# A change to a kernel

A Trainium2 kernel in raw Bass. Each change is traced through the code before it is run; then its result is given, and at the end why.

## The inputs

From the reference program:

~~~python
D_MODEL = 1024
BATCH = 1
SEQ = 512
DEPTH = 1
D_MIX = D_MODEL
DA_HEADS = 4
DA_HEAD_DIM = 64
DA_VAL_DIM = 2 * DA_HEAD_DIM
DA_QK = DA_HEADS * 2 * DA_HEAD_DIM
DA_WIDTH = DA_HEADS * DA_VAL_DIM
ML_HEADS = 4
ML_HEAD_DIM = (D_MIX - DA_WIDTH) // ML_HEADS
ML_WIDTH = ML_HEADS * ML_HEAD_DIM
ML_CONV = 4
ML_CHUNK = 64
IN_SPLITS = (DA_QK, DA_QK, DA_WIDTH, ML_WIDTH, ML_WIDTH, ML_WIDTH, ML_WIDTH, ML_HEADS, ML_HEADS)
N_IN = sum(IN_SPLITS)
MEM_LEN = 256
X_HEADS = 4
X_HEAD_DIM = D_MODEL // X_HEADS
N_GROUPS = 4
EXPERTS_PER_GROUP = 8
N_EXPERTS = N_GROUPS * EXPERTS_PER_GROUP
TOP_K = 2
D_EXPERT = 512
MOE_BLOCK = 128
Q_BLOCK = 128
ROPE_THETA = 10000.0
EPS = 1e-6
DEPTH_2 = 2
D_CONV = 512
CONV_WIDTH = 31
N_HEADS = 8
D_HEAD_OUT = 64
D_ATTN = N_HEADS * D_HEAD_OUT
D_MIX_2 = D_CONV + D_ATTN
Q_LORA = 256
KV_LORA = 128
N_IDX_HEADS = 8
D_IDX = 64
TOPK_MAX = 256
N_BUCKETS = 32
MAX_DISTANCE = 128
D_IN_PROJ = sum(SPLIT_SIZES)
_drawn_inputs = setup_inputs
def setup_inputs(seed=0):
    out = dict(first_inputs(seed))
    for name, value in second_inputs(seed + 1).items():
        if name != "x":
            out[name + "_2"] = value
    return out
def setup_inputs(seed=0):
    import zlib
    import numpy as np
    out = dict(_drawn_inputs(seed))
    spreads = {}
    factors = {'ml_conv_b': 3.072,
     'ml_norm_g': 3.132,
     'norm_x_g': 4.985,
     'norm_mem_g': 5.74,
     'b_router_group': 11.576,
     'b_router_expert': 5.286,
     'conv_b_2': 3.305,
     'conv_ln_b_2': 4.816,
     'q_norm_g_2': 3.356}
    for name, (base, spread) in spreads.items():
        noise = np.random.default_rng([zlib.crc32(name.encode()), seed]).standard_normal(out[name].shape)
        drawn = base * np.exp(spread * noise) if base else spread * noise
        out[name] = jnp.asarray(drawn.astype(out[name].dtype))
    for name, factor in factors.items():
        out[name] = (out[name] * factor).astype(out[name].dtype)
    return out
~~~

## The kernel

This version passes the check below. Parts that the changes do not touch are left out, as marked.

~~~python
import math
from contextlib import ExitStack
import numpy as np
import concourse.bass as bass
from concourse import mybir
F32 = mybir.dt.float32
U32 = mybir.dt.uint32
ALU = mybir.AluOpType
ACT = mybir.ActivationFunctionType
AX = mybir.AxisListType
T = 512
D = 1024
EPS = 1e-6
BIG = -1.0e30
TAKEN = -3.0e38
SLOTS = 5
NE = 32
CAP = 512
BLK = 64
NX = 15
def layout(fields):
    at, n = {}, 0
    for name, w in fields:
        at[name] = (n, w)
        n += w
    return at, n
CONSTS = [
    ("ident", 128), ("flip", 128), ("causal", 128), ("causalT", 128), ("ones", 128), ("swap", 128),
    ("before", 128), ("iota8", 8), ("iota32", 32), ("slotid", 8), ("high", 1), ("half", 1),
    ("cos", 512), ("sin", 512), ("sel4", 512), ("bucket", 384), ("pad", 128),
]
PARAMS = [
    ("gmix", 8), ("gx", 8), ("gmem", 8), ("subln", 1), ("lam", 256), ("mconvw", 32), ("mconvb", 8),
    ("mgate", 8), ("mnorm", 4), ("brout", 36), ("relb", 8), ("c", 8), ("rel31", 8),
] + [(n + str(l), w) for l in range(2) for n, w in (
    ("gpre", 8), ("bshift", 8), ("bscale", 8), ("convw", 124), ("convb", 4), ("lng", 4), ("lnb", 4),
    ("qg", 2), ("kvg", 1))]
C_AT, C_N = layout(CONSTS)
P_AT, P_N = layout(PARAMS)
class Queue:
    def __init__(self, eng, sem, serial):
        self.eng = eng
        self.sem = sem
        self.serial = serial
        self.n = 0
        self.seen = {}
    def wait(self, toks):
        for t in toks:
            if t is None:
                continue
            if isinstance(t, list):
                self.wait(t)
                continue
            sem, v = t
            if self.seen.get(sem.name, 0) < v:
                self.seen[sem.name] = v
                self.eng.wait_ge(sem, v)
    def __call__(self, fn, *toks, own=None):
        self.wait(toks)
        if (self.serial if own is None else own) and self.n:
            self.wait([(self.sem, self.n)])
        self.n += 1
        fn(self.eng).then_inc(self.sem, 1)
        return (self.sem, self.n)
    def plain(self, fn, *toks):
        self.wait(toks)
        fn(self.eng)
    def dma(self, fn, sem, count, *toks):
        self.wait(toks)
        if self.n:
            self.wait([(self.sem, self.n)]) if self.serial else None
        count[0] += 16
        fn(self.eng).then_inc(sem, 16)
        return (sem, count[0])
    def now(self):
        return (self.sem, self.n) if self.n else None
class Banks:
    def __init__(self, tiles):
        self.tiles = tiles
        self.free = [None] * len(tiles)
        self.held = [False] * len(tiles)
        self.at = 0
    def get(self):
        assert not all(self.held)
        i = self.at % len(self.tiles)
        while self.held[i]:
            self.at += 1
            i = self.at % len(self.tiles)
        self.at += 1
        self.held[i] = True
        return i, self.tiles[i], self.free[i]
    def release(self, i, tok):
        self.free[i] = tok
        self.held[i] = False
def build(nc, a, out, stop=None, dbg=None):
    ctx = ExitStack()
    with ctx:
        def sem(name):
            return ctx.enter_context(nc.semaphore(name))
        nfree = 53000
        arena = ctx.enter_context(nc.sbuf_tensor("arena", [128, nfree], F32))
        banks = Banks([ctx.enter_context(nc.psum_tensor(f"bank{i}", [128, 512], F32)) for i in range(8)])
        top = [0]
        def region(n):
            at = top[0]
            top[0] += n
            assert top[0] <= nfree, top[0]
            return at
        def view(at, *shape):
            n = 1
            for s in shape:
                n *= s
            v = arena[:, at:at + n]
            if len(shape) == 2:
                v = v.rearrange("p (a b) -> p a b", a=shape[0])
            elif len(shape) == 3:
                v = v.rearrange("p (a b c) -> p a b c", a=shape[0], b=shape[1])
            return v
        h3_d = nc.dram_tensor("h3_rows", [T, D], F32).ap()
        y_d = nc.dram_tensor("y_rows", [2 * T, D], F32).ap()
        tab_d = nc.dram_tensor("slot_rows", [(NE + 1) * CAP, 1], U32).ap()
        u_d = nc.dram_tensor("bias_rows", [8, 384], F32).ap()
        PE = Queue(nc.tensor, sem("pe"), False)
        V = Queue(nc.vector, sem("dve"), True)
        A = Queue(nc.scalar, sem("act"), True)
        G = Queue(nc.gpsimd, sem("pool"), True)
        SP = Queue(nc.sync, sem("sp"), False)
# ... lines 128 to 132 left out
        def fetch(src, *shape):
            s = ring_next[0] % SLOTS
            ring_next[0] += 1
            dst = view(ring_at + s * 4096, *shape)
            tok = SP.dma(lambda e: e.dma_start(dst, src), ring_sem[s], ring_n[s], ring_free[s])
            return dst, tok, s
        def borrow():
            s = ring_next[0] % SLOTS
            ring_next[0] += 1
            return ring_at + s * 4096, ring_free[s], s
        def done_with(slot, tok):
            ring_free[slot] = tok
        def rows(w, k, n):
            return w.rearrange("(p k) n -> p k n", k=k)
# ... lines 147 to 155 left out
        def C(name, lo=0, hi=None):
            at, w = C_AT[name]
            return cst[:, at + lo:at + (w if hi is None else hi)]
        def P(name, lo=0, hi=None):
            at, w = P_AT[name]
            return prm[:, at + lo:at + (w if hi is None else hi)]
        ident = C("ident")
        X = view(region(4096), 4, 1024)
# ... lines 164 to 167 left out
        HT = view(HT_at, 8, 512)
        MOD = view(region(32), 4, 8)
        CACT = view(region(8), 8)
# ... lines 171 to 174 left out
        def small(n):
            if small_next[0] + n > 600:
                small_next[0] = 0
            at = small_next[0]
            small_next[0] += n
            return sm[:, at:at + n]
# ... lines 181 to 184 left out
        def fence():
            return [PE.now(), V.now(), A.now(), G.now()]
        turn = [0]
        def evac(dst, src, *toks, eng=None):
            turn[0] += 1
            if eng is None:
                eng = "av"[turn[0] % 2]
            if eng == "v":
                return V(lambda e: e.tensor_copy(dst, src), *toks, own=False)
            return A(lambda e: e.copy(dst, src), *toks, own=False)
        def rsqrt(dst, src, scale, tok):
            n = dst.shape[1]
            t = V(lambda e: e.tensor_scalar(dst, src, scale, EPS, ALU.mult, ALU.add), tok)
            return G(lambda e: e.tensor_tensor(dst, dst, C("half").broadcast_to([128, n]), ALU.pow), t)
        def dump(name, ap, *toks):
            if dbg is not None and name in dbg:
                t = SP.dma(lambda e: e.dma_start(dbg[name], ap), s_out, n_out, *fence())
                for q in (PE, V, A, G):
                    q.wait([t])
        def norm_rows(src, nt, junk, xn, tok, free):
            ss = small(nt)
            for t in range(nt):
                tt = A(lambda e, t=t: e.activation(junk, src[:, t, :], ACT.Square, accum_out=ss[:, t:t + 1]),
                       tok, free)
            r = small(nt)
            tt = rsqrt(r, ss, 1.0 / D, tt)
            for t in range(nt):
                tt = V(lambda e, t=t: e.tensor_scalar(xn[:, t, :], src[:, t, :], r[:, t:t + 1], None, ALU.mult),
                       tt, free, own=False)
            return tt
        def to_features(xn, nt, dst, scale, bias, tok, free):
# ... lines 216 to 235 left out
            return toks
        def PE_t(o, i, idn, *toks, last=True):
            if last:
                return PE(lambda e: e.transpose(o, i, idn), *toks)
            PE.plain(lambda e: e.transpose(o, i, idn), *toks)
        def mm(o, pairs, *toks, first=True, end=True, signal=True):
            PE.wait(toks)
            n = len(pairs)
            for j, (l, r) in enumerate(pairs):
                f = lambda e, j=j, l=l, r=r: e.matmul(o, l, r, start=(first and j == 0), stop=(end and j == n - 1))
                if j == n - 1 and signal:
                    return PE(f)
                PE.plain(f)
        def pipelined(steps, pace=1, between=None):
            live = []
            for s in [x for st in steps for x in [st] + [None] * (pace - 1)] + [None] * 16:
                if s is not None:
                    live.insert(0, s)
                for g in list(live):
                    if next(g, g) is g:
                        live.remove(g)
                if between is not None:
                    between()
            assert not live
        def chains(*lists):
            n = max(len(c) for c in lists)
            last = [None] * len(lists)
            for i in range(n):
                for j, c in enumerate(lists):
                    for fn in c[i * len(c) // n:(i + 1) * len(c) // n]:
                        last[j] = V(fn, last[j], own=last[j] is None)
            return V.now()
        GG = [view(c_at + C_AT["cos"][0] + l * 1024, 1024) for l in range(2)]
# ... lines 269 to 271 left out
        mod_free = [None]
        def modulate(l, part, n, acc, *toks):
            w, tw, sl = fetch(rows(a[f"w_ada{l}"], 8, 3072)[:, :, part * 1024 + n * 512:part * 1024 + n * 512 + 512], 8, 512)
            V(lambda e: e.tensor_scalar(acc, w[:, 0, :], CACT[:, 0:1], None, ALU.mult), tw, t_cact, mod_free[0], list(toks))
            for k in range(1, 8):
                tv = V(lambda e: e.scalar_tensor_tensor(out=acc, in0=w[:, k, :], scalar=CACT[:, k:k + 1], in1=acc,
                                                        op0=ALU.mult, op1=ALU.add))
            done_with(sl, tv)
            return tv
        def modulated(l, part, acc, tv):
            i, b, bt = banks.get()
            av = acc.rearrange("p (q k) -> p k q", k=8)
            PE.wait([tv, bt])
            for k in range(8):
                tp = mm(b[:, k:k + 1], [(av[:, k, :], C("ones", 0, 1))], signal=(k == 7))
# ... lines 287 to 295 left out
        def gate_columns(l, n, acc, bg, bp, tv, tb, t_free):
            i, b, bt = banks.get()
            tp = mm(b[:, :], [(C("ones"), acc)], tv, bt)
            mod_free[0] = tp
            V(lambda e: e.tensor_tensor(bg, bg, b[:, :], ALU.add), tp, tb)
            tv = V(lambda e: e.tensor_tensor(GG[l][:, n * 512:(n + 1) * 512], bg, bp, ALU.mult), t_free)
            banks.release(i, tv)
            return tv
        xn_at = base
        XN = view(xn_at, 4, 1024)
# ... lines 306 to 308 left out
        for q in range(4):
            ta = A(lambda e: e.activation(junk, X[:, q, :], ACT.Square, accum_out=x_ss[:, q:q + 1]), t_x[q])
            tr = rsqrt(x_ss[:, q:q + 1], x_ss[:, q:q + 1], 1.0 / D, [ta, t_c])
            t.append(V(lambda e: e.tensor_scalar(XN[:, q, :], X[:, q, :], x_ss[:, q:q + 1], None, ALU.mult), tr,
                       own=False))
        s_c2 = sem("s_c2")
        t_c2 = A.dma(lambda e: e.dma_start(cst[:, c_first:], a["consts"][:, c_first:]), s_c2, [0])
        th = to_features(XN, 4, HT, P("gmix"), None, [t, t_c], None)
        dump("hT", HT, th)
        bar = fence()
        top[0] = base
        QT = view(region(2048), 4, 512)
        KT = view(region(2048), 4, 512)
        VV = view(region(2048), 4, 512)
        MQ = view(region(2048), 4, 512)
        MK = view(region(2048), 4, 512)
        MV = view(region(4 * 4 * 129), 4, 4, 129)
        MO = view(region(2048), 4, 512)
        GT = view(region(32), 4, 8)
        scr = top[0]
        w_in = rows(a["w_in"], 8, 3592)
        macc = view(nfree - 600 - 1024, 1024)
        mods = [(l, part, n) for l in range(2) for part in range(2) for n in range(2)]
        mod_last = []
        def next_mod():
            if mod_last:
                modulated(*mod_last.pop())
            if mods:
                l, part, n = mods.pop(0)
                tv = modulate(l, part, n, macc[:, n * 512:(n + 1) * 512], bar)
                if n == 1:
                    mod_last.append((l, part, macc, tv))
        raw_at = region(2 * 512)
        rt_at = region(2 * 512)
        for qi, dst in ((0, QT), (1, KT)):
            w, tw, sl = fetch(w_in[:, :, qi * 512:(qi + 1) * 512], 8, 512)
            for f in range(4):
                i, b, bt = banks.get()
                tp = mm(b[:, :], [(w[:, k, f * 128:(f + 1) * 128], HT[:, k, :]) for k in range(8)], tw, th, bt)
                j = (qi * 4 + f) % 2
                raw = view(raw_at + j * 512, 512)
                tmp = view(rt_at + j * 512, 512)
                te = A(lambda e, raw=raw, b=b, qi=qi: e.activation(raw, b[:, :], ACT.Copy, scale=0.125 if qi == 0 else 1.0),
                       tp, bar, V.now())
                banks.release(i, te)
# ... lines 354 to 364 left out
        def token_major(w, tw, act, put, *toks):
            for t in range(4):
                i, b, bt = banks.get()
                tp = mm(b[:, :], [(act[:, k, t * 128:(t + 1) * 128], w[:, k, :]) for k in range(8)], tw, bt, *toks)
                banks.release(i, put(t, b, tp))
            return tp
        w, tw, sl = fetch(w_in[:, :, 1024:1536], 8, 512)
        tp = token_major(w, tw, HT, lambda t, b, tp: evac(VV[:, t, :], b[:, :], tp, bar))
# ... lines 373 to 381 left out
        last = [None, None]
        for qi, dst in ((0, MQ), (1, MK)):
            w, tw, sl = fetch(w_in[:, :, 1536 + qi * 512:2048 + qi * 512], 8, 512)
            for f in range(4):
# ... lines 386 to 394 left out
                for j in range(1, 4):
                    tv = V(lambda e, g=g, j=j, pz=pz, ac=ac: e.scalar_tensor_tensor(
                        out=ac, in0=pz[:, 1 + j:513 + j], scalar=cw[:, g * 4 + j:g * 4 + j + 1], in1=ac,
                        op0=ALU.mult, op1=ALU.add))
                last[g % 2] = tv
                t_mqk = A(lambda e, ac=ac, f=f, dst=dst: e.activation(dst[:, f, :], ac, ACT.Silu), tv, bar)
                last[g % 2] = t_mqk if g < 8 else last[g % 2]
            done_with(sl, tp)
            next_mod()
        dump("MQ", MQ)
        dump("MK", MK)
        w, tw, sl = fetch(w_in[:, :, 2560:3072], 8, 512)
        t_one = V(lambda e: e.memset(MV[:, :, :, 128:129], 1.0), bar)
        tp = token_major(w, tw, HT, lambda t, b, tp: evac(
            MV[:, t, :, 0:128], b[:, :].rearrange("p (h e) -> p h e", h=4), tp, bar))
        done_with(sl, tp)
        next_mod()
        w, tw, sl = fetch(w_in[:, :, 3072:3584], 8, 512)
        tp = token_major(w, tw, HT, lambda t, b, tp: A(
            lambda e: e.activation(MO[:, t, :], b[:, :], ACT.Sigmoid), tp, bar))
        done_with(sl, tp)
        next_mod()
        w, tw, sl = fetch(w_in[:, :, 3584:3592], 8, 8)
        i, b, bt = banks.get()
        for t in range(4):
            tp = mm(b[:, t * 8:t * 8 + 8], [(HT[:, k, t * 128:(t + 1) * 128], w[:, k, :]) for k in range(8)], tw, bt)
        done_with(sl, tp)
        t_g = V(lambda e: e.tensor_tensor(GT, b[:, 0:32].rearrange("p (t g) -> p t g", t=4),
                                          P("mgate").unsqueeze(1).broadcast_to([128, 4, 8]), ALU.add), tp, bar)
        banks.release(i, t_g)
        next_mod()
        next_mod()
        assert not mods and not mod_last
        bar = fence()
        lam = P("lam")
        lt = small(128)
        ls = small(2)
        nlam = small(1)
        V(lambda e: e.tensor_tensor(lt.rearrange("p (a b) -> p a b", a=2),
                                    lam.rearrange("p (a c b) -> p a c b", a=2, c=2)[:, :, 0, :],
                                    lam.rearrange("p (a c b) -> p a c b", a=2, c=2)[:, :, 1, :], ALU.mult), t_c)
        t = V(lambda e: e.tensor_reduce(ls, lt.rearrange("p (a b) -> p a b", a=2), AX.X, ALU.add))
        le = small(2)
        t = A(lambda e: e.activation(le, ls, ACT.Exp), t)
        V(lambda e: e.tensor_tensor(nlam, le[:, 1:2], le[:, 0:1], ALU.subtract), t)
        V(lambda e: e.tensor_scalar(nlam, nlam, -(0.8 - 0.6 * math.exp(0.0)), None, ALU.add))
        gp_at, gp_free, gp_slot = borrow()
        gp = [view(gp_at + j * 512, 512)[0:4, :] for j in range(6)]
        gi, gf, g0, g1, g2, g3 = gp
        for part, dst in ((0, gi), (1, gf)):
            i, b, bt = banks.get()
            for t in range(4):
                tp = PE_t(b[0:4, t * 128:(t + 1) * 128], GT[:, t, 4 * part:4 * part + 4], ident, t_g, bt,
                          last=(t == 3))
            tv = V(lambda e: e.tensor_copy(dst, b[0:4, :]), tp, gp_free)
            banks.release(i, tv)
        V(lambda e: e.tensor_scalar(g0, gf, -1.0, None, ALU.mult))
        t = V(lambda e: e.tensor_tensor(g0, g0, gf, ALU.max))
        A(lambda e: e.activation(g0, g0, ACT.Exp, scale=-1.0), t)
        t = A(lambda e: e.activation(g0, g0, ACT.Ln, bias=1.0))
        V(lambda e: e.scalar_tensor_tensor(out=g1, in0=gf, scalar=0.0, in1=g0, op0=ALU.min, op1=ALU.subtract), t)
        V(lambda e: e.memset(g2, 0.0))
        V(lambda e: e.tensor_tensor_scan(g0, g1, g2, 0.0, ALU.add, ALU.add))
        V(lambda e: e.tensor_tensor(g1, gi, g0, ALU.subtract))
        V(lambda e: e.tensor_tensor_scan(g2, g1, g1, 0.0, ALU.max, ALU.max))
        V(lambda e: e.tensor_tensor(g3, g0, g2, ALU.add))
        t = V(lambda e: e.tensor_scalar(g2, g2, -1.0, None, ALU.mult))
        tg = A(lambda e: e.activation(g3, g3, ACT.Exp, scale=-1.0), t)
        Y = view(HT_at, 4, 1024)
        top[0] = scr
# ... lines 465 to 468 left out
        ST = view(region(128), 8, 16)
        out_bank = {}
        def da_step(h, t):
            nk = (t + 1) * 128
            st = ST[:, (h * 4 + t) % 8, :]
            bs = [banks.get() for _ in range(2)]
            PE.wait([t_qk, bs[0][2], bs[1][2]])
            for m in range(2):
                tp = mm(bs[m][1][:, 0:nk], [(QT[64 * m:64 * m + 64, h, t * 128:(t + 1) * 128],
# ... lines 478 to 518 left out
        bar = fence()
        KX = view(base + 8192, 8, 256)
        VX = view(base + 10240, 2, 1024)
        M = view(base + 2048, 2, 1024)
# ... lines 523 to 526 left out
        i, b, bt = banks.get()
# ... lines 528 to 531 left out
        GS = small(32)
# ... lines 533 to 535 left out
        YM = Y[:, :, 512:1024]
# ... lines 537 to 542 left out
        DN = view(region(64), 8, 8)
        em = GS[:, 16:32].rearrange("p (t h) -> p t h", t=4)
        def ml_head(h):
# ... lines 546 to 548 left out
            NB, NBM = nb[:, 0:512], nb[:, 512:1024]
# ... lines 550 to 598 left out
        bar = fence()
# ... lines 600 to 622 left out
        SQ = view(base, 4, 512)
        s4 = small(16)
        r4 = small(16)
        def per_head(yv, s):
            return V(lambda e: e.tensor_reduce(s, yv.rearrange("p t (h e) -> p t h e", h=4), AX.X, ALU.add))
        def wide(s):
            return s.rearrange("p (t h) -> p t h", t=4).unsqueeze(3).broadcast_to([128, 4, 4, 128])
        def heads(v):
            return v.rearrange("p t (h e) -> p t h e", h=4)
        YD = Y[:, :, 0:512]
# ... lines 633 to 646 left out
        YT = view(base + 4096, 8, 512)
# ... lines 648 to 657 left out
                te = V(lambda e, b=b, k=k: e.tensor_scalar(YT[:, k, :], b[:, :], P("mnorm", k - 4, k - 3), None,
                                                           ALU.mult), tp, bar)
# ... lines 660 to 678 left out
        def norm_after(xn, jk, free, gain=None, t_gain=None, then=None):
            ss = small(4)
            toks, wait = [], []
            def after(t, tok):
                if t is not None:
                    ta = A(lambda e: e.activation(jk, X[:, t, :], ACT.Square, accum_out=ss[:, t:t + 1]), tok, free)
                    wait.append((t, rsqrt(ss[:, t:t + 1], ss[:, t:t + 1], 1.0 / D, ta)))
                if t != 0:
                    q, tr = wait.pop(0)
                    if gain is None:
                        tv = V(lambda e: e.tensor_scalar(xn[:, q, :], X[:, q, :], ss[:, q:q + 1], None, ALU.mult), tr, free)
# ... lines 690 to 696 left out
        XN = view(base, 4, 1024)
# ... lines 698 to 700 left out
        def finish(tok):
            SP.dma(lambda e: e.dma_start(out.rearrange("(t p) d -> p t d", p=128), X), s_out, n_out, tok)
            SP.wait([(s_out, n_out[0])])
        if stop == "mixer":
            return finish(t_X)
        bar = fence()
        OT = view(base, 8, 512)
        QX = view(base + 4096, 8, 512)
# ... lines 709 to 714 left out
        BG = view(region(512), 512)
        BP = view(region(512), 512)
        i, b, bt = banks.get()
        tp = mm(b[0:8, 0:384], [(P("relb")[0:32, :], C("bucket")[0:32, :])], bt)
        UR = BG[:, 0:384]
# ... lines 720 to 724 left out
        gates = [(l, n) for l in range(2) for n in range(2)]
        gate_last = []
        gate_free = [[t_ud, bar]]
        def next_gate():
            if gate_last:
                l, n, tv = gate_last.pop()
                gate_free[0] = gate_columns(l, n, macc, BG, BP, tv, (s_bg, n_bg[0]), t_u)
            if gates:
                l, n = gates.pop(0)
                for dst, name in ((BG, "b_gate"), (BP, "g_post")):
                    G.dma(lambda e: e.dma_start(dst, a[name + str(l)][:, n * 512:(n + 1) * 512].broadcast_to([128, 512])),
                           s_bg, n_bg, gate_free[0])
                gate_last.append((l, n, modulate(l, 2, n, macc, bar)))
# ... lines 738 to 751 left out
        XS = view(region(128), 8, 16)
        pt_toks = {}
        def x_step(h, t):
            PT = view(PXT_at + (h % 2) * 1024, 2, 512)
# ... lines 756 to 797 left out
        XN = view(base + 4096, 4, 1024)
        REP = view(base + 8192, 1024)
        s_g = sem("s_g")
        n_g = [0]
        bar = fence()
# ... lines 803 to 806 left out
        def store_rows(t, tok):
            h3_toks.append(A.dma(lambda e: e.dma_start(h3_d[t * 128:(t + 1) * 128, :], XN[:, t, :]), s_h3, n_h3, tok))
# ... lines 809 to 815 left out
        bar = fence()
        top[0] = base
        TAB = view(region(132), 132).bitcast(U32)
        W12 = view(region(8), 2, 4)
        IDX = view(region(32), 32).bitcast(U32)
        IDY = view(region(32), 32).bitcast(U32)
        XE = view(region(16), 16).bitcast(U32)
        XR = view(region(16), 16).bitcast(U32)
        XT_ = view(region(1), 1).bitcast(U32)
        IXR = view(region(2), 2).bitcast(U32)
        IXF = view(region(2), 2)
        IXY = view(region(2), 2).bitcast(U32)
        moe_at = top[0]
        top[0] = base + 8192 + 1024
        s_tab = sem("s_tab")
# ... lines 831 to 835 left out
        toks = []
        for k in range(8):
            i, b, bt = banks.get()
            for tt in range(4):
                tp = PE_t(b[:, tt * 128:(tt + 1) * 128], XN[:, tt, :].rearrange("p (q k) -> p k q", k=8)[:, k, :], ident,
                          t, bt, last=(tt == 3))
            te = evac(HT[:, k, :], b[:, :], tp)
            banks.release(i, te)
            toks.append(te)
        w, tw, sl = fetch(rows(a["w_router"], 8, 36), 8, 36)
        i, b, bt = banks.get()
        for tt in range(4):
            tp = mm(b[:, tt * 36:(tt + 1) * 36], [(HT[:, k, tt * 128:(tt + 1) * 128], w[:, k, :]) for k in range(8)],
                    tw, toks, bt)
        done_with(sl, tp)
        LG = view(region(144), 4, 36)
        t = V(lambda e: e.tensor_tensor(LG, b[:, 0:144].rearrange("p (t g) -> p t g", t=4),
                                        P("brout").unsqueeze(1).broadcast_to([128, 4, 36]), ALU.add), tp)
        banks.release(i, t)
        GP = view(region(32), 4, 8)
        GM = view(region(32), 4, 8)
        GI = view(region(32), 4, 8).bitcast(U32)
        gif = view(region(4), 4)
        gw = view(region(4), 4)
        GE = view(region(16), 4, 4)
        OHG = view(region(16), 4, 4)
        EL = view(region(32), 4, 8)
        ELT = view(region(32), 4, 8)
        EM = view(region(32), 4, 8)
        EI = view(region(32), 4, 8).bitcast(U32)
        EID = view(region(8), 2, 4)
        ex = view(region(4), 4)
        dn4 = view(region(4), 4)
        AH = view(region(256), 8, 32)
        AS = view(region(128), 4, 32)
        PP = view(region(256), 8, 32)
        DST = view(region(8), 8)
        DSTU = view(region(8), 8).bitcast(U32)
        SIDU = view(region(8), 8).bitcast(U32)
        CN = view(region(32), 32)
        NB = view(region(32), 32)
        NT = view(region(32), 32)
        CU = view(region(32), 32)
        XC = view(region(NX * 32), NX, 32)
        xe = view(region(16), 16)
        xb = view(region(16), 16)
        TR = view(region(128), 128)
        TF = view(region(128), 128)
        V(lambda e: e.memset(GP, BIG))
        V(lambda e: e.tensor_copy(GP[:, :, 0:4], LG[:, :, 0:4]))
        for tt in range(4):
# ... lines 887 to 895 left out
        for g in range(4):
            o = EL if g == 0 else ELT
            V(lambda e: e.tensor_tensor(o, LG[:, :, 4 + 8 * g:12 + 8 * g], OHG[:, :, g:g + 1].broadcast_to([128, 4, 8]),
                                        ALU.mult))
            if g:
                V(lambda e: e.tensor_tensor(EL, EL, ELT, ALU.add))
        for tt in range(4):
# ... lines 903 to 910 left out
        for j in range(2):
            V(lambda e: e.tensor_copy(EID[:, j, :], EI[:, :, j]))
            V(lambda e: e.scalar_tensor_tensor(out=EID[:, j, :], in0=gif, scalar=8.0, in1=EID[:, j, :], op0=ALU.mult,
                                               op1=ALU.add))
        eid8 = EID.rearrange("p j t -> p (j t)")
        V(lambda e: e.tensor_tensor(AH, C("iota32").unsqueeze(1).broadcast_to([128, 8, 32]),
                                    eid8.unsqueeze(2).broadcast_to([128, 8, 32]), ALU.is_equal))
        t = V(lambda e: e.tensor_tensor(AS, AH[:, 0:4, :], AH[:, 4:8, :], ALU.add))
        i, b, bt = banks.get()
        for tt in range(4):
            mm(b[:, tt * 32:(tt + 1) * 32], [(C("ones") if q < tt else C("before"), AS[:, q, :]) for q in range(tt + 1)],
               t, bt)
        tp = mm(b[:, 128:160], [(C("ones"), AS[:, q, :]) for q in range(4)])
        V(lambda e: e.tensor_tensor(PP.rearrange("p (j t) e -> p j (t e)", j=2),
                                    b[:, 0:128].unsqueeze(1).broadcast_to([128, 2, 128]),
                                    AH.rearrange("p (j t) e -> p j (t e)", j=2), ALU.mult), tp)
        V(lambda e: e.tensor_reduce(DST, PP, AX.X, ALU.add))
        V(lambda e: e.scalar_tensor_tensor(out=DST, in0=eid8, scalar=float(CAP), in1=DST, op0=ALU.mult, op1=ALU.add))
        V(lambda e: e.tensor_copy(DSTU, DST))
        t_dst = V(lambda e: e.tensor_copy(SIDU, C("slotid")))
        t = V(lambda e: e.tensor_copy(CN, b[:, 128:160]))
        banks.release(i, t)
        V(lambda e: e.tensor_scalar(NB, CN, float(BLK), None, ALU.is_gt))
        for lim in range(2 * BLK, CAP, BLK):
            V(lambda e: e.scalar_tensor_tensor(out=NB, in0=CN, scalar=float(lim), in1=NB, op0=ALU.is_gt, op1=ALU.add))
        V(lambda e: e.memset(NT, 0.0))
        V(lambda e: e.tensor_tensor_scan(CU, NB, NT, 0.0, ALU.add, ALU.add))
        V(lambda e: e.tensor_copy(XT_, CU[:, 31:32]))
        turns = C("iota32", 0, NX)
        V(lambda e: e.tensor_tensor(XC, CU.unsqueeze(1).broadcast_to([128, NX, 32]),
                                    turns.unsqueeze(2).broadcast_to([128, NX, 32]), ALU.is_le))
        xe = xe[:, 0:NX]
        xb = xb[:, 0:NX]
        V(lambda e: e.tensor_reduce(xe, XC, AX.X, ALU.add))
        V(lambda e: e.tensor_tensor(XC, XC, NB.unsqueeze(1).broadcast_to([128, NX, 32]), ALU.mult))
        V(lambda e: e.tensor_reduce(xb, XC, AX.X, ALU.add))
        V(lambda e: e.tensor_tensor(xb, turns, xb, ALU.subtract))
# ... lines 948 to 967 left out
        i, b, bt = banks.get()
        PE_t(b[0:64, 0:32], TF[0:32, 0:64], ident[0:32, 0:32], t, bt, last=False)
        tp = PE_t(b[:, 32:64], TR[0:32, :], ident[0:32, 0:32])
        V(lambda e: e.tensor_copy(IDX[0:64, :], b[0:64, 0:32]), tp)
        t_idx = V(lambda e: e.tensor_copy(IDY, b[:, 32:64]))
        banks.release(i, t_idx)
        bar = fence()
        top[0] = moe_at
        xg_at = region(2 * 1024)
        xt_at = region(2 * 512)
        hs_at = region(2 * 512)
        ht_at = region(2 * 256)
        yb_at = region(2 * 512)
        s_xg = [sem("s_xg0"), sem("s_xg1")]
        n_xg = [[0], [0]]
        s_ys = [sem("s_ys0"), sem("s_ys1")]
        n_ys = [[0], [0]]
        for j in range(2):
            V(lambda e: e.memset(view(xg_at + j * 1024, 1024), 0.0), bar)
        t_z = V.now()
        free_x = [t_z, t_z]
        free_h = [None, None]
        sc_done = [None, None]
        ht_free = [None, None]
        xt_free = [None, None]
        s_xi = sem("s_xi")
        n_xi = [0]
        y_h = y_d.rearrange("r (n c) -> (r n) c", n=2)
        def w_block(name, e, k):
            return a[name][e].rearrange("(p k) n -> p k n", k=k)
        def gather(q, idx, *toks):
            j = q % 2
            return G.dma(lambda e: e.indirect_dma_start(
                out=view(xg_at + j * 1024, 1024)[0:BLK, :], out_offset=None, in_=h3_d,
                in_offset=bass.IndirectOffsetOnAxis(ap=idx, axis=0), bounds_check=T - 1, oob_is_err=False),
                s_xg[j], n_xg[j], free_x[j], list(toks))
        def block_up(q, w1s, w3s, tg_):
            j = q % 2
            xg = view(xg_at + j * 1024, 1024)[0:BLK, :].rearrange("p (q k) -> p k q", k=8)
            xt = view(xt_at + j * 512, 8, BLK)
            i, b, bt = banks.get()
            for k in range(8):
                tp = PE_t(b[:, k * BLK:(k + 1) * BLK], xg[:, k, :], ident[0:BLK, 0:BLK], tg_, bt, last=(k == 7))
            te = evac(xt, b[:, :].rearrange("p (k s) -> p k s", k=8), tp, xt_free[j], eng="v")
            banks.release(i, te)
# ... lines 1013 to 1015 left out
            i, b, bt = banks.get()
            PE.wait([tw1, tw3, te, bt])
            for k in range(8):
                mm(b[0:BLK, :], [(xt[:, k, :], w1[:, k, :])], first=(k == 0), end=(k == 7), signal=False)
# ... lines 1020 to 1028 left out
        def block_down(q, w2s, th_, idy):
# ... lines 1030 to 1040 left out
            i, b, bt = banks.get()
            PE.wait([te, tw2, bt])
            for k in range(4):
                for n in range(2):
# ... lines 1045 to 1070 left out
        for q in queues:
            q.wait([t_xe])
        _, (total,) = nc.values_load_multi_w_load_instructions(XT_[0:1, 0:1], min_val=0, max_val=NX)
        for x_ in range(NX):
# ... lines 1075 to 1077 left out
            with nc.If(total > x_):
# ... lines 1079 to 1092 left out
                block_down(x_, wv[2], tu, IXY[:, 0:1])
                SP.wait([PE.now(), V.now(), sc_done])
            with nc.Else():
                for q, n0 in zip(queues, before):
# ... lines 1097 to 1105 left out
        bar = fence()
# ... lines 1107 to 1109 left out
        REP = view(region(1024), 1024)
# ... lines 1111 to 1124 left out
        def final_norm(t, n):
            ta = A(lambda e: e.activation(junk, X[:, t, :], ACT.Square, accum_out=xs1[:, n * 4 + t:n * 4 + t + 1]),
                   V.now(), own=False)
            return rsqrt(xs1[:, n * 4 + t:n * 4 + t + 1], xs1[:, n * 4 + t:n * 4 + t + 1], 1.0 / D, ta)
        def first_part(t):
            for j in range(2):
                V(lambda e: e.scalar_tensor_tensor(out=X[:, t, :], in0=Y01[j][:, t, :], scalar=W12[:, j, t:t + 1],
                                                   in1=X[:, t, :], op0=ALU.mult, op1=ALU.add), t_y[t])
            if stop != "moe":
                rs1.append(final_norm(t, 0))
        def second_part(t):
            V(lambda e: e.scalar_tensor_tensor(out=X[:, t, :], in0=X[:, t, :], scalar=xs1[:, t:t + 1], in1=REP,
                                               op0=ALU.mult, op1=ALU.mult), rs1[t], t_rep)
            rs1.append(final_norm(t, 1))
        def third_part(t):
            t_xn.append(V(lambda e: e.tensor_scalar(XN2[:, t, :], X[:, t, :], xs1[:, 4 + t:5 + t], None, ALU.mult),
                          rs1[4 + t]))
# ... lines 1142 to 1151 left out
        bar = fence()
        top[0] = base
        TB = view(region(2048), 8, 256)
        GA_GC = region(4096)
        YT2 = view(GA_GC, 8, 512)
        GC = view(GA_GC, 4, 512)
        GA = view(GA_GC + 2048, 4, 512)
        YC = view(region(2048), 4, 512)
        PADC = view(region(4 * 542), 4, 542)
        CQ = view(region(1024), 2, 512)
        KV = view(region(512), 512)
        KVT = view(region(512), 4, 128)
        KI = view(region(512), 512)
        WI = view(region(32), 4, 8)
        MADD = view(region(2048), 4, 512)
        QI_at = region(2048)
        QI = view(QI_at, 4, 512)
        QQ = view(HT_at, 8, 512)
# ... lines 1170 to 1175 left out
        XN = view(xn2_at, 4, 1024)
        junk = view(t1_at, 1024)
        FH = view(QI_at, 8, 256)
# ... lines 1179 to 1192 left out
        def inverse_root(dst, src, scale, *toks):
            V(lambda e: e.tensor_scalar(dst, src, scale, EPS, ALU.mult, ALU.add), *toks)
            t = A(lambda e: e.activation(dst, dst, ACT.Sqrt), V.now())
            return V(lambda e: e.reciprocal(dst, dst), t)
        def norm_tile(t, tok, *free):
            ss = small(1)
            r = small(1)
            ta = A(lambda e: e.activation(junk, X[:, t, :], ACT.Square, accum_out=ss), tok, list(free))
            tr = rsqrt(r, ss, 1.0 / D, ta)
            return V(lambda e: e.tensor_scalar(XN[:, t, :], X[:, t, :], r, None, ALU.mult), tr, list(free), own=False)
        def layer(l, t_xn):
# ... lines 1204 to 1209 left out
            def feat(w, lo, m=128):
                return [(w[:, k, lo:lo + m], HT[:, k, :]) for k in range(8)]
            wu, twu, slu = fetch(w_in2[:, :, 0:512], 8, 512)
            wg, twg, slg = fetch(w_in2[:, :, 512:1024], 8, 512)
            def glu_products(f):
                iu, bu, btu = banks.get()
                mm(bu[:, :], feat(wu, f * 128), twu, btu, th)
                ig, bg, btg = banks.get()
                return iu, bu, ig, bg, mm(bg[:, :], feat(wg, f * 128), twg, btg)
            def glu_gate(f, iu, bu, ig, bg, tp):
                it, sg, tt = tmp.get()
                ta = A(lambda e: e.activation(sg, bg[:, :], ACT.Sigmoid), tp, tt)
                banks.release(ig, ta)
                tv = V(lambda e: e.tensor_tensor(PADC[:, f, 30:542], sg, bu[:, :], ALU.mult), ta)
                tmp.release(it, tv)
                banks.release(iu, tv)
            cw = P(f"convw{l}")
            def conv_taps(f):
                yc, x = YC[:, f, :], PADC[:, f, :]
                ops = [lambda e: e.tensor_scalar(yc, x[:, 0:512], cw[:, f * 31:f * 31 + 1], P(f"convb{l}", f, f + 1),
                                                 ALU.mult, ALU.add)]
                for j in range(1, 31):
                    ops.append(lambda e, j=j: e.scalar_tensor_tensor(
                        out=yc, in0=x[:, j:j + 512], scalar=cw[:, f * 31 + j:f * 31 + j + 1], in1=yc,
                        op0=ALU.mult, op1=ALU.add))
                return ops
# ... lines 1236 to 1305 left out
            def index_scores(t):
                nk = (t + 1) * 128
                S = MADD[:, t, 0:nk]
                for h2 in range(4):
                    bs = [banks.get() for _ in range(2)]
                    PE.wait([bs[0][2], bs[1][2], t_qi, t_ki])
                    for m in range(2):
                        tp = mm(bs[m][1][:, 0:nk], [(QI[64 * m:64 * m + 64, h2, t * 128:(t + 1) * 128],
# ... lines 1314 to 1327 left out
            def best_keys(t):
                nk = (t + 1) * 128
                S = MADD[:, t, 0:nk]
                m8 = M8[:, t - 1, :]
                ops = [lambda e: e.tensor_tensor(S[:, nk - 128:nk], S[:, nk - 128:nk], C("causal"), ALU.add)]
                for r_ in range(16):
                    ops.append(lambda e: e.max(m8, S))
                    ops.append(lambda e: e.match_replace(S, m8, S, TAKEN))
                ops.append(lambda e: e.tensor_scalar(S, S, -2.0e38, BIG, ALU.is_gt, ALU.mult))
                return ops
# ... lines 1338 to 1358 left out
            def conv_out(t_yc):
                w, tw, sl = fetch(a[f"w_pw2{l}"].rearrange("(k p) n -> p k n", p=128), 4, 512)
                for f in range(4):
                    i, b, bt = banks.get()
                    tp = mm(b[:, :], [(w[:, k, f * 128:(f + 1) * 128], YC[:, k, :]) for k in range(4)], tw, t_yc, bt)
                    t_y1 = V(lambda e: e.tensor_tensor(GC[:, f, :], GC[:, f, :], b[:, :], ALU.mult), tp, t_gate)
                    banks.release(i, t_y1)
                done_with(sl, tp)
                return t_y1, tp
            wq, twq, slq = fetch(a[f"w_uq{l}"].rearrange("(k p) n -> p k n", p=128), 2, 1024)
            def queries(h0, h1):
                for h in range(h0, h1):
                    i, b, bt = banks.get()
                    tp = mm(b[:, :], [(wq[:, k, h * 128:(h + 1) * 128], CQ[:, k, :]) for k in range(2)], twq, bt)
                    t = A(lambda e: e.activation(QQ[:, h, :], b[:, :], ACT.Copy, scale=128 ** -0.5), tp, t_proj)
                    banks.release(i, t)
                return t, tp
# ... lines 1376 to 1407 left out
            def rest_of_selection():
                if rest:
                    top3_last[0] = V(rest.pop(0), top3_last[0], own=False)
            wv, twv, slv = fetch(a[f"w_uv{l}"].rearrange("h c d -> c h d"), 8, 64)
            DS = view(region_ds, 8, 16)
# ... lines 1413 to 1415 left out
            def attend(t, h0, g):
# ... lines 1417 to 1473 left out
                if (h0 + g) % 4 == 0:
# ... lines 1475 to 1479 left out
                    iv, bv, btv = banks.get()
                    PE.wait([te, twv, btv])
                    h4 = h0 + g - 4
                    for c in range(2):
# ... lines 1484 to 1528 left out
        t_X, _ = layer(1, t_xn)
        finish(t_X)
def bucket_of(n):
    n = np.maximum(n, 0)
    nf = np.maximum(n, 1).astype(np.float32)
    ratio = np.log(nf / np.float32(16)) / np.float32(math.log(8.0))
    large = 16 + (ratio * np.float32(16)).astype(np.int32)
    return np.where(n < 16, n, np.minimum(large, 31))
def constants():
    c = np.zeros((128, C_N), np.float32)
    def put(name, v):
        at, w = C_AT[name]
        v = np.asarray(v, np.float32)
        c[:v.shape[0], at:at + v.shape[1]] = v
# ... lines 1543 to 1558 left out
    put("iota8", np.tile(np.arange(8), (128, 1)))
    put("iota32", np.tile(np.arange(32), (128, 1)))
# ... lines 1561 to 1564 left out
def kernel(**inputs):
    import concourse.bacc as _bacc
    from concourse.bass_utils import run_bass_kernel_spmd as _run
    arrays = arrange(inputs)
    nc = _bacc.Bacc("TRN2", target_bir_lowering=False, num_devices=1)
    aps = {n: nc.dram_tensor("in_" + n, v.shape, mybir.dt.from_np(v.dtype), kind="ExternalInput").ap()
           for n, v in arrays.items()}
    out = nc.dram_tensor("out_0", (T, D), F32, kind="ExternalOutput").ap()
    build(nc, aps, out)
    r = _run(nc, [{"in_" + n: v for n, v in arrays.items()}], core_ids=[0])
    return r.results[0]["out_0"].reshape(1, T, D)
def arrange(inputs):
    i = {k: np.asarray(v) for k, v in inputs.items()}
    prm = np.zeros((128, P_N), np.float32)
    def put(name, v):
        at, w = P_AT[name]
        prm[:v.shape[0], at:at + w] = v
    def cols(v, k=8):
        return v.reshape(128, k)
    def chunks(v, k):
        return v.reshape(k, 128).transpose(1, 0)
    def every(v):
        return np.broadcast_to(v.reshape(1, -1), (128, v.size))
    put("gmix", cols(i["norm_mix_g"][0]))
    put("gx", cols(i["norm_x_g"][0]))
    put("gmem", cols(i["norm_mem_g"][0]))
    put("subln", i["da_subln_g"][0].reshape(128, 1))
    put("lam", every(i["da_lambda"][0]))
    put("mconvw", i["ml_conv_w"][0, :, 0, :].reshape(4, 8, 128).transpose(2, 1, 0).reshape(128, 32))
    put("mconvb", chunks(i["ml_conv_b"][0], 8))
    put("mgate", every(i["ml_gate_b"][0]))
    put("mnorm", chunks(i["ml_norm_g"][0], 4))
    put("brout", every(np.concatenate([i["b_router_group"][0], i["b_router_expert"][0]])))
    put("relb", i["rel_bias_2"])
    put("rel31", every(i["rel_bias_2"][31]))
    put("c", cols(i["c_2"][0]))
    for l in range(2):
        s = str(l)
        put("gpre" + s, cols(i["g_pre_2"][l]))
        put("bshift" + s, cols(i["b_ada_2"][l, 0:1024]))
# ... lines 1605 to 1632 left out
~~~

## The check

Each version is built for the chip and then run in the instruction-level simulator with its race detector on. The run must end, and the outputs must be finite and agree with the reference within bounds. A version can fail by a data race, a semaphore race, a deadlock, NaN or inf, wrong values, a read of memory that it has not written, or a refusal by the build. The simulator fills memory that was never written with NaN and refuses most reads of bytes that still belong to an earlier tile.

## Change 1, to the kernel above

~~~diff
--- before.py
+++ after.py
@@ -31,7 +31,7 @@
 ]
 PARAMS = [
     ("gmix", 8), ("gx", 8), ("gmem", 8), ("subln", 1), ("lam", 256), ("mconvw", 32), ("mconvb", 8),
-    ("mgate", 8), ("mnorm", 4), ("brout", 36), ("relb", 8), ("c", 8), ("rel31", 8),
+    ("mgate", 1), ("mnorm", 4), ("brout", 36), ("relb", 8), ("c", 8), ("rel31", 8),
 ] + [(n + str(l), w) for l in range(2) for n, w in (
     ("gpre", 8), ("bshift", 8), ("bscale", 8), ("convw", 124), ("convb", 4), ("lng", 4), ("lnb", 4),
     ("qg", 2), ("kvg", 1))]
@@ -324,7 +324,6 @@
         MK = view(region(2048), 4, 512)
         MV = view(region(4 * 4 * 129), 4, 4, 129)
         MO = view(region(2048), 4, 512)
-        GT = view(region(32), 4, 8)
         scr = top[0]
         w_in = rows(a["w_in"], 8, 3592)
         macc = view(nfree - 600 - 1024, 1024)
@@ -415,12 +414,20 @@
         done_with(sl, tp)
         next_mod()
         w, tw, sl = fetch(w_in[:, :, 3584:3592], 8, 8)
+        gp_at, gp_free, gp_slot = borrow()
+        gp = [view(gp_at + j * 512, 512)[0:4, :] for j in range(6)]
+        gi, gf, g0, g1, g2, g3 = gp
         i, b, bt = banks.get()
-        for t in range(4):
-            tp = mm(b[:, t * 8:t * 8 + 8], [(HT[:, k, t * 128:(t + 1) * 128], w[:, k, :]) for k in range(8)], tw, bt)
+        PE.wait([tw, bt])
+        for k in range(8):
+            for m in range(2):
+                tp = mm(b[32 * m:32 * m + 4, :], [(w[:, k, 4 * m:4 * m + 4], HT[:, k, :])], first=(k == 0), end=(k == 7),
+                        signal=(k == 7 and m == 1))
         done_with(sl, tp)
-        t_g = V(lambda e: e.tensor_tensor(GT, b[:, 0:32].rearrange("p (t g) -> p t g", t=4),
-                                          P("mgate").unsqueeze(1).broadcast_to([128, 4, 8]), ALU.add), tp, bar)
+        mg = P("mgate")
+        for m, dst in ((0, gi), (1, gf)):
+            t_g = V(lambda e: e.tensor_scalar(dst, b[32 * m:32 * m + 4, :], mg[32 * m:32 * m + 4, 0:1], None, ALU.add),
+                    tp, gp_free)
         banks.release(i, t_g)
         next_mod()
         next_mod()
@@ -438,16 +445,6 @@
         t = A(lambda e: e.activation(le, ls, ACT.Exp), t)
         V(lambda e: e.tensor_tensor(nlam, le[:, 1:2], le[:, 0:1], ALU.subtract), t)
         V(lambda e: e.tensor_scalar(nlam, nlam, -(0.8 - 0.6 * math.exp(0.0)), None, ALU.add))
-        gp_at, gp_free, gp_slot = borrow()
-        gp = [view(gp_at + j * 512, 512)[0:4, :] for j in range(6)]
-        gi, gf, g0, g1, g2, g3 = gp
-        for part, dst in ((0, gi), (1, gf)):
-            i, b, bt = banks.get()
-            for t in range(4):
-                tp = PE_t(b[0:4, t * 128:(t + 1) * 128], GT[:, t, 4 * part:4 * part + 4], ident, t_g, bt,
-                          last=(t == 3))
-            tv = V(lambda e: e.tensor_copy(dst, b[0:4, :]), tp, gp_free)
-            banks.release(i, tv)
         V(lambda e: e.tensor_scalar(g0, gf, -1.0, None, ALU.mult))
         t = V(lambda e: e.tensor_tensor(g0, g0, gf, ALU.max))
         A(lambda e: e.activation(g0, g0, ACT.Exp, scale=-1.0), t)
@@ -844,14 +841,31 @@
             toks.append(te)
         w, tw, sl = fetch(rows(a["w_router"], 8, 36), 8, 36)
         i, b, bt = banks.get()
-        for tt in range(4):
-            tp = mm(b[:, tt * 36:(tt + 1) * 36], [(HT[:, k, tt * 128:(tt + 1) * 128], w[:, k, :]) for k in range(8)],
-                    tw, toks, bt)
+        PE.wait([tw, toks, bt])
+        for k in range(8):
+            m = 64 * (k % 2)
+            tp = mm(b[m:m + 36, :], [(w[:, k, :], HT[:, k, :])], first=(k < 2), end=(k >= 6), signal=(k == 7))
         done_with(sl, tp)
+        LR = view(region(512), 512)
+        for m in (0, 64):
+            te = A(lambda e: e.copy(LR[m:m + 36, :], b[m:m + 36, :]), tp, bar)
+        banks.release(i, te)
+        halves = []
+        for m in (0, 64):
+            i, b, bt = banks.get()
+            halves.append((i, b))
+            for tt in range(4):
+                c = tt * 36
+                tp = PE_t(b[:, c:c + 36], LR[m:m + 36, tt * 128:(tt + 1) * 128], ident[m:m + 36, m:m + 36], te, bt,
+                          last=(tt == 3))
+        for q in range(2):
+            t_z = V(lambda e: e.memset(view(moe_at + q * 1024, 1024), 0.0), bar)
         LG = view(region(144), 4, 36)
-        t = V(lambda e: e.tensor_tensor(LG, b[:, 0:144].rearrange("p (t g) -> p t g", t=4),
+        t = V(lambda e: e.tensor_tensor(LG, halves[0][1][:, 0:144].rearrange("p (t g) -> p t g", t=4),
                                         P("brout").unsqueeze(1).broadcast_to([128, 4, 36]), ALU.add), tp)
-        banks.release(i, t)
+        t = V(lambda e: e.tensor_tensor(LG, LG, halves[1][1][:, 0:144].rearrange("p (t g) -> p t g", t=4), ALU.add))
+        for i, _ in halves:
+            banks.release(i, t)
         GP = view(region(32), 4, 8)
         GM = view(region(32), 4, 8)
         GI = view(region(32), 4, 8).bitcast(U32)
@@ -917,19 +931,24 @@
                                     eid8.unsqueeze(2).broadcast_to([128, 8, 32]), ALU.is_equal))
         t = V(lambda e: e.tensor_tensor(AS, AH[:, 0:4, :], AH[:, 4:8, :], ALU.add))
         i, b, bt = banks.get()
-        for tt in range(4):
-            mm(b[:, tt * 32:(tt + 1) * 32], [(C("ones") if q < tt else C("before"), AS[:, q, :]) for q in range(tt + 1)],
-               t, bt)
-        tp = mm(b[:, 128:160], [(C("ones"), AS[:, q, :]) for q in range(4)])
+        AS_ = AS.rearrange("p t e -> p (t e)")
+        mm(b[:, 0:128], [(C("ones"), AS_)], t, bt)
+        tp = mm(b[:, 128:256], [(C("before"), AS_)])
+        CS = view(region(160), 5, 32)
+        RK = view(region(128), 4, 32)
+        V(lambda e: e.memset(CS[:, 0, :], 0.0), tp)
+        for q in range(4):
+            V(lambda e: e.tensor_tensor(CS[:, q + 1, :], CS[:, q, :], b[:, q * 32:(q + 1) * 32], ALU.add))
+        t = V(lambda e: e.tensor_tensor(RK, CS[:, 0:4, :], b[:, 128:256].rearrange("p (t e) -> p t e", t=4), ALU.add))
+        banks.release(i, t)
         V(lambda e: e.tensor_tensor(PP.rearrange("p (j t) e -> p j (t e)", j=2),
-                                    b[:, 0:128].unsqueeze(1).broadcast_to([128, 2, 128]),
-                                    AH.rearrange("p (j t) e -> p j (t e)", j=2), ALU.mult), tp)
+                                    RK.rearrange("p t e -> p (t e)").unsqueeze(1).broadcast_to([128, 2, 128]),
+                                    AH.rearrange("p (j t) e -> p j (t e)", j=2), ALU.mult))
         V(lambda e: e.tensor_reduce(DST, PP, AX.X, ALU.add))
         V(lambda e: e.scalar_tensor_tensor(out=DST, in0=eid8, scalar=float(CAP), in1=DST, op0=ALU.mult, op1=ALU.add))
         V(lambda e: e.tensor_copy(DSTU, DST))
         t_dst = V(lambda e: e.tensor_copy(SIDU, C("slotid")))
-        t = V(lambda e: e.tensor_copy(CN, b[:, 128:160]))
-        banks.release(i, t)
+        V(lambda e: e.tensor_copy(CN, CS[:, 4, :]))
         V(lambda e: e.tensor_scalar(NB, CN, float(BLK), None, ALU.is_gt))
         for lim in range(2 * BLK, CAP, BLK):
             V(lambda e: e.scalar_tensor_tensor(out=NB, in0=CN, scalar=float(lim), in1=NB, op0=ALU.is_gt, op1=ALU.add))
@@ -982,9 +1001,7 @@
         n_xg = [[0], [0]]
         s_ys = [sem("s_ys0"), sem("s_ys1")]
         n_ys = [[0], [0]]
-        for j in range(2):
-            V(lambda e: e.memset(view(xg_at + j * 1024, 1024), 0.0), bar)
-        t_z = V.now()
+        assert xg_at == moe_at
         free_x = [t_z, t_z]
         free_h = [None, None]
         sc_done = [None, None]
@@ -1592,7 +1609,10 @@
     put("lam", every(i["da_lambda"][0]))
     put("mconvw", i["ml_conv_w"][0, :, 0, :].reshape(4, 8, 128).transpose(2, 1, 0).reshape(128, 32))
     put("mconvb", chunks(i["ml_conv_b"][0], 8))
-    put("mgate", every(i["ml_gate_b"][0]))
+    gates = np.zeros((128, 1), np.float32)
+    gates[0:4, 0] = i["ml_gate_b"][0][0]
+    gates[32:36, 0] = i["ml_gate_b"][0][1]
+    put("mgate", gates)
     put("mnorm", chunks(i["ml_norm_g"][0], 4))
     put("brout", every(np.concatenate([i["b_router_group"][0], i["b_router_expert"][0]])))
     put("relb", i["rel_bias_2"])
~~~

### Trace

1. The hunks, in order.
   - PARAMS: `mgate` shrinks from 8 columns to 1, so later `prm` columns shift by 7.
   - `GT` is removed, so `scr` drops by 32.
   - Gates: `borrow()` moves up. The projection is now feature-major into one bank, partitions 0:4 and 32:36, with two V adds into `gi` and `gf`.
   - The old borrow and transpose block is removed, including its two banks and its `t_g` wait.
   - Router: matmuls to partitions 0:36 and 64:100 of one bank, A copies to `LR` (512 words), transposes to two banks, memsets at `moe_at`, two V adds into `LG`.
   - Ranks: two matmuls into columns 0:128 and 128:256, then `CS` (160) and `RK` (128), with `CN` taken from `CS`.
   - The old memsets give way to `assert xg_at == moe_at`.
   - `arrange`: `mgate` holds values on partitions 0:4 and 32:36.

2. `layout` recomputes all offsets, and `P(name)` and `put` both go through `P_AT`. `mg[32:36, 0:1]` reads rows that `gates[32:36, 0]` fills. V waited for `t_c` in the first `rsqrt` calls, so the load is ordered. Closed on the device side.

3. Is `i["ml_gate_b"][0][0]` a row of four? The old `every(i["ml_gate_b"][0])` flattens any shape to 8 values. A (2, 4) array gives the i-gate biases and then the f-gate biases, matching columns 0:4 and 4:8 of the old tile. A flat (8,) array would broadcast one scalar and be wrong. The code that draws this array is not printed and `arrange` is partly left out. The explicit flattening fits a two-row array, so nothing printed shows a fault.

4. Gate matmuls. k=0, m=0 writes `b[0:4, :]` with start; k=0, m=1 writes `b[32:36, :]` with start; k=3 adds to both; k=7, m=1 signals. Does the second start clear the first group's bits? The Trainium skill states that on trn2 the cleared region is the bank times the quadrants written. M=4 covers 32 partitions, so the groups sit in quadrants 0 and 1 and are independent. Both matmuls use all 128 rows and column tiles 0 and 32, so there is no pair of different row tiles. Each output is 512 fp32 columns, one bank.

5. Only the last matmul signals. The Trainium skill states that matmuls complete in program order, so `tp` covers all sixteen. `tw` and `bt` are waited explicitly, and PE waited for `th` in the Q/K projection.
   Value: out[g, token] = sum over k of w[:, k, g] times HT[:, k, token]. Tokens run 0..511 as t*128+p, exactly what the four transposes produced. `gf` takes PSUM partitions 32:36 and a scalar at 32:36, and writes partitions 0:4. There is one PSUM tensor input, and all starts are multiples of 32. Legal by the printed rules.

6. Waits lost with the removed block: `t_g` to PE and `tp` to V. The next user of `gf` is `V(... g0, gf, -1.0 ...)`; V is serial, so both adds are complete. `gp_free` is still waited for by the first write. `bar` guarded `GT` only; `gi` and `gf` live in the ring.

7. Is the borrowed slot safe now that it is taken earlier? Number the recent takes: MV weights 0, mod 1, MO weights 2, mod 3, gate weights 4, borrow 0. Slot 0 was given back with `done_with(sl, tp)`, a PE token that `gp_free` carries. Then comes `next_mod`: eight mods plus one flush make nine calls, two of them after the gates. The first of these fetches into slot 1 and the last only flushes. Before the change that fetch preceded the borrow, so the total number of takes is equal and `gp`'s life grows by one fetch.
   A fifth fetch before `gp` is given back would overwrite it. The give-back and later fetches are in lines left out. The printed lines show one fetch, so no overwrite is shown.

8. `GT` removed: no printed reader remains. `KX`, `VX` and `M` use fixed offsets from `base`, so `scr` moving by 32 changes nothing there.

9. Router matmuls. k=0 goes to partitions 0:36 with start, k=1 to 64:100 with start, k=5 to 64:100, k=6 and k=7 stop. M=36 rounds to two quadrants: 0-63 and 64-127. The regions are disjoint, so the starts do not clear each other. Even k sum in one half and odd k in the other; their total is the old logit up to fp32 rounding. `tp` at k=7 covers k=6 by program order.

10. `LR` is written by A at partitions 0:36 and 64:100 after `tp` and `bar`. A is serial, so the last `te` implies both copies. The transposes wait for `te` and read only those rows. The identity block `ident[64:100, 64:100]` is the diagonal block on the same partitions, so it is a true 36x36 identity. Output is [128, 36] at columns 0, 36, 72, 108.

11. Do the two halves collide? Rows 0:36 and rows 64:100 are different row tiles and may run together, and the Trainium skill warns about different row tiles in one bank and quadrant. Each half takes its own `banks.get()`, and the first is still held at the second get, so the banks differ. The bank holding the sums was released with `te`, which the transposes wait for. Closed by `halves.append((i, b))` after each get.

12. `LG`: the first add reads `halves[0]` after `tp` of the last transpose; PE order covers the first half. The second add reads `LG` and `halves[1]`, one PSUM input each time. Both banks are released with the second add's token.

13. Early memsets cover `moe_at` = base+243 up to base+2291. Live there? `XN` starts at base+4096, and `TAB` to `IXY` end at base+243. `OT` at base was read before `bar`, which the memset waits for. The new temporaries start at base+9216. The later `top[0] = moe_at` followed by `region(2 * 1024)` makes the assert hold. `gather` waits for `free_x = [t_z, t_z]`, a V token, and no printed line writes that area between. Lines 831 to 835 and 948 to 967 are left out.

14. Space: 800 more words past base+9216, while the later layer allocates more than 17000 words from the same `base`. No overflow.

15. Ranks. ones.T @ AS gives the total of each (t, e) on every partition; before.T @ AS gives the within-tile prefix. The second start clears bits only, and the first group is finished, so its data stays. `CS[0]`=0, `CS[1]`=total of tile 0, `CS[4]`=all four. `RK[tt] = CS[tt] + before_tt` equals the old chain: tt=0 adds nothing, tt=2 adds tiles 0 and 1, tt=3 adds 0 to 2. `CN = CS[:, 4, :]` equals the old four-term ones sum. The memset carries `tp`, and V is serial after it. The bank is released after `RK`, its last reader. `PP` reads two SBUF inputs that start at partition 0.

16. Weighing. No printed line shows a race, a missing wait, an illegal operand or a changed value. The riskiest new access is the pair of transposes from row tiles 0 and 64, closed by the separate banks. What stays open is unseen: the shape of `ml_gate_b` (wrong values) and the fetches before `gp` is given back. The forecast is a pass.

Verdict before the run: it passes the check (chance of passing: 80 in 100).

### Result

The version passed the check.

## Why change 1 passed

A near version failed with a data race:

~~~text
PsumBankConflict: PSUM bank conflict (core 0): PE WRITE(bank3) and the earlier PE WRITE(bank3) both use PSUM bank 3, partitions 0-31, and nothing orders them: the earlier instruction is PE instruction #989 and engine PE is only synchronized with PE instructions through #985. PSUM collision: two Tensor Engine matmuls from different row tiles (stationary operands at SBUF partitions 0 and 64, tiling mode 64x128) write the same PSUM bank quadrant (partitions 0-127 and 0-127) without ordering. The PE array runs different row tiles of one tiling mode concurrently; on trn2 this is NRT error 1004 (PSUM_COLLISION) at 4 or more fp32 columns per matmul and silently wrong sums at 1-2 columns.
[cut]
~~~

From that version to this one:

~~~diff
--- before.py
+++ after.py
@@ -851,17 +851,20 @@
             te = A(lambda e: e.copy(LR[m:m + 36, :], b[m:m + 36, :]), tp, bar)
         banks.release(i, te)
-        i, b, bt = banks.get()
+        halves = []
         for m in (0, 64):
+            i, b, bt = banks.get()
+            halves.append((i, b))
             for tt in range(4):
-                c = (m // 64 * 4 + tt) * 36
+                c = tt * 36
                 tp = PE_t(b[:, c:c + 36], LR[m:m + 36, tt * 128:(tt + 1) * 128], ident[m:m + 36, m:m + 36], te, bt,
-                          last=(m == 64 and tt == 3))
+                          last=(tt == 3))
         for q in range(2):
             t_z = V(lambda e: e.memset(view(moe_at + q * 1024, 1024), 0.0), bar)
         LG = view(region(144), 4, 36)
-        t = V(lambda e: e.tensor_tensor(LG, b[:, 0:144].rearrange("p (t g) -> p t g", t=4),
+        t = V(lambda e: e.tensor_tensor(LG, halves[0][1][:, 0:144].rearrange("p (t g) -> p t g", t=4),
                                         P("brout").unsqueeze(1).broadcast_to([128, 4, 36]), ALU.add), tp)
-        t = V(lambda e: e.tensor_tensor(LG, LG, b[:, 144:288].rearrange("p (t g) -> p t g", t=4), ALU.add))
-        banks.release(i, t)
+        t = V(lambda e: e.tensor_tensor(LG, LG, halves[1][1][:, 0:144].rearrange("p (t g) -> p t g", t=4), ALU.add))
+        for i, _ in halves:
+            banks.release(i, t)
         GP = view(region(32), 4, 8)
         GM = view(region(32), 4, 8)
~~~

The easiest place to break is the pair of router transposes. `LR[m:m + 36, ...]` for m = 0 and m = 64 puts the stationary operands on different row tiles, yet both write all 128 output partitions. The deciding rule is in the Trainium skill and in the message: row tiles of one tiling mode may run concurrently and must not write the same PSUM bank and quadrant unordered.

`i, b, bt = banks.get()` now stands inside `for m in (0, 64):`. The first bank is still held at the second call, so the banks differ. Each half signals at `last=(tt == 3)`, and both banks are released only after the second `LG` add.

The near version took one bank before the loop and separated the halves only by column, `c = (m // 64 * 4 + tt) * 36`. Its run reports two PE writes to bank 3 from stationary operands at SBUF partitions 0 and 64, tiling mode 64x128. The writing lines are not named; the m = 0 and m = 64 transposes are the likely pair. Separate columns do not help, because the rule goes by bank and quadrant.

The sums before them are safe otherwise: both column groups use all 128 rows and write disjoint quadrants.

On a chip. No chip run of this version is shown, and a pass in the simulator leaves that open.

The trace in hindsight. The forecast was right. Step 11 decided it: it named the row-tile hazard and closed it with the two held banks, which is the fault of the near version. The recounts hold: `moe_at` at base+243, the memsets ending at base+2291, 800 added words, and slot 0 met again at the fifth fetch after the borrow. Step 3 rested on an unprinted shape and step 7 on left-out fetches; the pass shows that the gate biases and `gp` come out right on this run's inputs.

To carry over. When a change splits matmuls or transposes over different stationary partition ranges, check that row tiles of one tiling mode write different PSUM banks (or quadrants) or are ordered; for them separate columns of one bank are not enough.
